# A change to a kernel

A Trainium2 kernel in raw Bass. Each change is traced through the code before it is run; then its result is given, and at the end why.

## The inputs

From the reference program:

~~~python
D_MODEL = 1024
BATCH = 1
SEQ = 512
DEPTH = 4
DEC_BATCH = 8
DEC_SEQ = 8
PAST_LEN = 1024
PAGE_SIZE = 128
N_MIXERS = 3
N_A_LAYERS = (DEPTH + 2) // 3
N_B_LAYERS = (DEPTH + 1) // 3
N_C_LAYERS = DEPTH // 3
A_HEAD = 64
A_HEADS = D_MODEL // A_HEAD
A_DECAY_LORA = 64
A_ICLR_LORA = 64
A_GATE_LORA = 128
A_GN_EPS = 64e-5
A_N_MIX = 6
B_HEAD = 64
B_HEADS = D_MODEL // B_HEAD
Q_BLOCK = 128
C_WIDTH = 3
D_FF = 2816
FFN_WIDTH = 3
RMS_EPS = 1e-6
POOL_NUM = 5
POOL_DEN = 4
kernel_name = "hybrid_rwkv7_fox_shortconv_convffn_step"
~~~

The reference program's inputs, by name, type and shape:

~~~text
x_prompt: float32 [1, 512, 1024]
x_sample: float32 [8, 8, 1024]
state_wkv: float32 [2, 8, 16, 64, 64]
state_shift: float32 [2, 8, 1024]
cache_k: float32 [1, 80, 128, 16, 64]
cache_v: float32 [1, 80, 128, 16, 64]
cache_logf: float32 [1, 80, 128, 16]
state_conv_mix: float32 [1, 8, 2, 1024]
state_conv_ffn: float32 [4, 8, 2, 2816]
page_table: int32 [8, 8]
norm_mix_g: float32 [4, 1024]
norm_ffn_g: float32 [4, 1024]
a_mu: float32 [2, 6, 1024]
a_w_rkv: float32 [2, 3, 1024, 1024]
a_w0: float32 [2, 1024]
a_w1: float32 [2, 1024, 64]
a_w2: float32 [2, 64, 1024]
a_a0: float32 [2, 1024]
a_a1: float32 [2, 1024, 64]
a_a2: float32 [2, 64, 1024]
a_g1: float32 [2, 1024, 128]
a_g2: float32 [2, 128, 1024]
a_k_k: float32 [2, 1024]
a_k_a: float32 [2, 1024]
a_r_k: float32 [2, 16, 64]
a_lnx_g: float32 [2, 1024]
a_lnx_b: float32 [2, 1024]
a_w_out: float32 [2, 1024, 1024]
b_w_in: float32 [1, 1024, 4112]
b_f_bias: float32 [1, 16]
b_q_norm_g: float32 [1, 64]
b_k_norm_g: float32 [1, 64]
b_w_out: float32 [1, 1024, 1024]
c_w_in: float32 [1, 1024, 3072]
c_conv_w: float32 [1, 3, 1024]
c_w_out: float32 [1, 1024, 1024]
f_w_up: float32 [4, 1024, 5632]
f_conv_w: float32 [4, 3, 2816]
f_conv_b: float32 [4, 2816]
f_w_down: float32 [4, 2816, 1024]
~~~

## The kernel

This version passes the check below. Parts that the changes do not touch are left out, as marked.

~~~python
from contextlib import ExitStack
import numpy as np
import concourse.bass as bass
from concourse import mybir
F32 = mybir.dt.float32
F32R = mybir.dt.float32r
I32 = mybir.dt.int32
ALU = mybir.AluOpType
ACT = mybir.ActivationFunctionType
AX = mybir.AxisListType
P = 128
D = 1024
KD = D // P
TP = 512
NS, TS = 8, 8
TSN = NS * TS
T = TP + TSN
# ... lines 18 to 22 left out
CH = 8
# ... lines 24 to 53 left out
def const_columns():
    where, at = {}, 0
    for name, w in (("ones", P), ("ident", P), ("heads", P), ("neg", P), ("identr", P), ("negr", P), ("m8", TSN),
                    ("seq", NS), ("negn", NS * TS), ("qm", TS), ("hs", 30), ("h16", 16), ("s64", TSN), ("hq4", 4),
# ... lines 58 to 61 left out
CONS, NCON = const_columns()
# ... lines 63 to 68 left out
DECAY = float(np.exp(-0.5))
# ... lines 70 to 78 left out
def build_program(nc, I, O, mixers=MIXERS):
# ... lines 80 to 82 left out
    with ctx:
# ... lines 84 to 86 left out
        def sb(name, shape, dt=F32):
            return at(name, shape, dt, m.take(4 * int(np.prod(shape))))
# ... lines 89 to 92 left out
        xh, xl = sb("xh", [KD, T], F32R), sb("xl", [KD, T], F32R)
# ... lines 94 to 96 left out
        ones, ident, heads = (con[:, CONS[k][0]:CONS[k][0] + P] for k in ("ones", "ident", "heads"))
# ... lines 98 to 120 left out
        lf = at("lf", [T], F32, b.take(4 * T))
        nlf = at("nlf", [TP], F32, b.take(4 * TP))
        fq = at("fq", [4, 16], F32, b.take(4 * 64))
        col = at("col", [64], F32, b.take(256))
        pgs = at("pgs", [64], I32, b.take(256))
        KR = 6
        kp = at("kp", [KR, D], F32, b.take(4 * KR * D))
# ... lines 128 to 132 left out
        at_pm = b.take(4 * (8 * P + TSN))
        pm, lfp = at("pm", [8 * P + TSN], F32, at_pm), at("lfp", [8, NS, 16], F32, at_pm)
# ... lines 135 to 143 left out
        vp = at("vp", [KR, D], F32, kv_.take(4 * KR * D))
        ft = at("ft", [8 * P], F32, kv_.take(32 * P))
        vtn = at("vtn", [D], F32, kv_.take(4 * D))
# ... lines 147 to 171 left out
        lora2 = at("lora2", [2 * D], F32, a2.take(8 * D))
# ... lines 173 to 197 left out
        s_mm = sem("s_mm")
        s_ev = [sem("s_ev0"), sem("s_ev1")]
# ... lines 200 to 208 left out
        (b_hsq, b_hsm, b_hrt, b_hrc, b_hn, b_f, b_ft, b_fe, b_nl, b_pr, b_ms, b_pg, b_lfp, b_out, b_vtp, b_vts,
# ... lines 210 to 224 left out
        plan, c, n = {}, 0, 0
        conv0, hist_of, rows, loads = {}, {}, 0, 0
        NRES = 0
        NCONST = 3
        for layer, (kind, idx) in enumerate(mixers):
            names = []
# ... lines 231 to 237 stand in the diff
                names += [("out", 8, 8)]
            names += [("up", 44, 44), ("down", 24, 8)]
            for name, nch, ntile in names:
                ph = Ph()
                ph.c0, ph.nch, ph.n0, ph.ntile = c, nch, n, ntile
                ph.res = NRES
# ... lines 244 to 248 left out
                plan[layer, name] = ph
                c, n = c + nch, n + ntile
        NCHUNK = c
        n_norm, row0, raw_norm, in_place = {}, {}, {}, {}
        q = r0 = 0
        for layer, (kind, _) in enumerate(mixers):
            if kind != "n":
                n_norm[layer, "mix"] = q
                q += 1
                if kind == "a":
                    row0[layer, "mix"] = r0
                    r0 += len(MIX) * KD
                else:
                    raw_norm[layer, "mix"] = len(raw_norm)
            n_norm[layer, "ffn"] = q
            q += 1
            raw_norm[layer, "ffn"] = len(raw_norm)
# ... lines 266 to 271 left out
        def norm_behind(layer, name):
            nxt = (layer, "ffn") if name == "out" else (layer + 1, "mix")
            if nxt not in raw_norm:
                return None
            return PC["gm" if nxt[1] == "mix" else "gf", nxt[0]], raw_norm[nxt]
        def turns(n):
            return n // 2 + 1
        block = ctx.enter_context(nc.Block())
        def weights_in(sp, first, last):
            def load(c, i=0):
                if not isinstance(i, int) or c >= RAWS:
                    sp.wait_ge(s_lo, i * RAWS + c - RAWS + 1)
                src = I["w"][c] if isinstance(i, int) else I["w"][bass.ds(i * RAWS + c, 1)].rearrange("o p c -> p (o c)")
                sp.dma_start(raw[:, c % RAWS], src.rearrange("p (k c) -> p k c", c=P)).then_inc(s_raw[c % RAWS], 16)
# ... lines 286 to 290 left out
            if n > 1:
                with sp.Fori(0, n) as i:
# ... lines 293 to 298 left out
        def split_hi(act, c, i=0, step=0):
# ... lines 300 to 302 left out
            if c >= SPL:
                act.wait_ge(s_mm, i * step + c - SPL + 1)
            act.activation(wh[:, c % SPL], raw[:, c % RAWS], ACT.Copy).then_inc(s_hi, 1)
# ... lines 306 to 311 left out
        def chunk_mm(pe, c, n, rh, rl, k0=0, nk=CH, first=True, last=True, i=0, cstep=0, nstep=0, row_ready=None,
                     row_used=None, between=None):
            pe.wait_ge(s_lo, i * cstep + c + 1)
            if first:
                pe.wait_ge(s_ev[n % 2], i * (nstep // 2) + turns(n))
            for k in range(nk):
                if between is not None and k == nk // 2:
                    between()
                if row_ready is not None:
                    pe.wait_ge(row_ready[0], row_ready[1] + k)
                for a in range(2):
                    out = pst(n % 2, a * HT, (a + 1) * HT)
                    rhs_h, rhs_l = rh[:, k0 + k, a * HT:(a + 1) * HT], rl[:, k0 + k, a * HT:(a + 1) * HT]
                    w_h, w_l = wh[:, c % SPL, k], wl[:, c % SPL, k]
                    pe.matmul(out, w_h, rhs_h, start=(first and k == 0), stop=False)
                    pe.matmul(out, w_h, rhs_l, start=False, stop=False)
                    mm = pe.matmul(out, w_l, rhs_h, start=False, stop=(last and k == nk - 1))
                if row_used is not None and k < nk - 1:
                    mm.then_inc(row_used, 1)
            mm.then_inc(s_mm, 1)
# ... lines 332 to 335 left out
        def norm_act(act, q, to):
            act.activation(warm[:], eps[:], ACT.Sqrt)
            act.wait_ge(s_squ, KD + q * (2 + KD))
            act.activation(to[:], pst(STAT), ACT.Sqrt, bias=eps[:], scale=1.0 / D).then_inc(s_rs, 1)
        def raw_hi(act, g, k, i=0):
# ... lines 341 to 343 left out
            act.activation(xh[:, bass.ds(i * 4 + k, 1)], x[:, bass.ds(i * 4 + k, 1)], ACT.Copy,
                           scale=par[:, bass.ds(i * 4 + gain + k, 1)]).then_inc(s_gh, 1)
        def raw_lo(dve, g, k, i=0):
# ... lines 347 to 350 left out
            dve.scalar_tensor_tensor(xl[:, bass.ds(i * 4 + k, 1)], x[:, bass.ds(i * 4 + k, 1)],
                                     par[:, bass.ds(i * 4 + gain + k, 1)],
                                     xh[:, bass.ds(i * 4 + k, 1)].bitcast(F32), ALU.mult, ALU.subtract)\
# ... lines 354 to 368 left out
        def rounds(eng, n, ph, flat_=False):
            if flat_ or ph.c0 + ph.nch == NCHUNK:
# ... lines 371 to 374 left out
        def res_act(act, ph, per, g=None, place=None):
            r = ph.res
            act.wait_ge(s_squ, squ0(r))
            act.activation(sq[:, 1], x[:, 0], ACT.Copy, scale=0.0).then_inc(s_sq, 1)
            for i in rounds(act, 2, ph, place is not None):
                for j in range(4):
                    for e in range(per - 1):
                        split_hi(act, ph.c0 + per * j + e + 2, i, 4 * per)
# ... lines 383 to 386 left out
                    n = ph.n0 + j
                    act.wait_ge(s_ev[n % 2], i * 2 + turns(n) + 1)
# ... lines 389 to 393 left out
                    split_hi(act, ph.c0 + per * j + per + 1, i, 4 * per)
        def res_dve(dve, ph, per, g=None, place=None):
            for i in rounds(dve, 2, ph, place is not None):
                for j in range(4):
                    for e in range(per - 1):
                        split_lo(dve, ph.c0 + per * j + e + 2, i, 4 * per)
# ... lines 400 to 402 left out
                    n = ph.n0 + j
                    dve.wait_ge(s_mm, i * 4 * per + ph.c0 + per * (j + 1))
                    row = x[:, bass.ds(i * 4 + j, 1)]
                    dve.tensor_tensor(row, row, pst(n % 2).rearrange("p (o t) -> p o t", o=1), ALU.add)\
                        .then_inc(s_ev[n % 2], 1)
                    if g is not None and (place is None or i * 4 + j == KD - 1):
                        raw_lo(dve, g, j, i)
                    split_lo(dve, ph.c0 + per * j + per + 1, i, 4 * per)
        def last_squares(pe, r):
            add_squares(pe, 1, sq0(r) + 1 + KD, stop=True)
        def res_pe(pe, ph, per, rh, rl, ready, row_ready=None, g=None, place=None):
# ... lines 414 to 418 left out
            for i in rounds(pe, 2, ph, place is not None):
                for j in range(4):
                    used = s_gu if place is not None and i * 4 + j == KD - 1 else None
                    for e, (k0, nk) in enumerate(parts):
                        chunk_mm(pe, ph.c0 + per * j + e, ph.n0 + j, rh, rl, k0, nk, e == 0, e == per - 1,
# ... lines 424 to 431 left out
        def first_chunk(pe, c, n, q, e):
            chunk_mm(pe, c, n, xh, xl, row_ready=(s_gl, KD * e + 1), between=lambda: last_squares(pe, q - 1))
# ... lines 434 to 441 left out
        def up_act(act, layer):
            ph = plan[layer, "up"]
            fb, fw, up = PC["fb", layer], PC["fw", layer], conv0[layer, "up"]
            with act.Fori(0, KF // 2) as i:
                for u in range(2):
                    c, n, p = ph.c0 + 2 * u, ph.n0 + 2 * u, up + u
                    split_hi(act, c + 2, i, 4)
                    act.wait_ge(s_ev[n % 2], i * 2 + turns(n) + 1)
# ... lines 450 to 455 left out
                    act.wait_ge(s_ev[(n + 1) % 2], i * 2 + turns(n + 1) + 1)
                    act.activation(hh[:, bass.ds(i * 2 + u, 1)], one(hf[:]), ACT.Copy).then_inc(s_hh, 1)
        def up_dve(dve, layer):
            ph = plan[layer, "up"]
            fw, up = PC["fw", layer], conv0[layer, "up"]
            with dve.Fori(0, KF // 2) as i:
                for u in range(2):
                    c, n, p = ph.c0 + 2 * u, ph.n0 + 2 * u, up + u
                    dve.wait_ge(s_mm, i * 4 + c + 1)
                    dve.wait_ge(s_pad, i * 2 + p + 1)
                    by_norm(dve, lambda part: hist(gate[:, u], part), lambda part: tok(pst(n % 2), part), rstd[:])\
                        .then_inc(s_ev[n % 2], 1)
# ... lines 468 to 479 left out
                    dve.wait_ge(s_mm, i * 4 + c + 2)
                    dve.wait_ge(s_sr, i * 2 + p + 1)
                    dve.tensor_tensor(tok(hf[:], 0), hist(conv[:, u], 0), tok(pst((n + 1) % 2), 0), ALU.mult)
                    dve.tensor_tensor(tok(hf[:], 1), hist(conv[:, u], 1), tok(pst((n + 1) % 2), 1),
                                      ALU.mult).then_inc(s_ev[(n + 1) % 2], 1)
# ... lines 485 to 489 left out
        def conv_pool(pool, layer, name, e):
            ph, r0, load = plan[layer, name], conv0[layer, name], hist_of[layer, name]
# ... lines 492 to 496 left out
            with pool.Fori(0, (KF if name == "up" else KD) // 2) as i:
                for u in range(2):
                    n, r = ph.n0 + per * u + per - 2, r0 + u
# ... lines 500 to 505 left out
                    pool.wait_ge(s_ev[n % 2], i * per + turns(n) + 1)
# ... lines 507 to 510 left out
        def convmix_act(act, layer):
            ph, fw, r0 = plan[layer, "in"], PC["cw", 0], conv0[layer, "in"]
            with act.Fori(0, 2) as i:
                for j in range(4):
                    c, n, r, u = ph.c0 + 3 * j, ph.n0 + 3 * j, r0 + j, j % 2
                    split_hi(act, c + 2, i, 12)
                    split_hi(act, c + 3, i, 12)
                    act.wait_ge(s_ev[(n + 1) % 2], i * 6 + turns(n + 1) + 1)
                    act.activation(conv[:, u, 2:GW], gate[:, u, 0:GW - 2], ACT.Copy,
                                   scale=par[:, bass.ds(i * 4 + fw + j, 1)]).then_inc(s_t0, 1)
                    split_hi(act, c + 4, i, 12)
                    act.wait_ge(s_ev[(n + 2) % 2], i * 6 + turns(n + 2) + 1)
                    act.activation(hh[:, bass.ds(i * 4 + j, 1)], one(hf[:]), ACT.Copy).then_inc(s_hh, 1)
        def convmix_dve(dve, layer):
            ph, fw, r0 = plan[layer, "in"], PC["cw", 0], conv0[layer, "in"]
            with dve.Fori(0, 2) as i:
                for j in range(4):
                    c, n, r, u = ph.c0 + 3 * j, ph.n0 + 3 * j, r0 + j, j % 2
                    dve.wait_ge(s_mm, i * 12 + c + 1)
                    dve.tensor_tensor(sq[:, u], pst(n % 2), rs2[:], ALU.mult).then_inc(s_ev[n % 2], 1)
                    split_lo(dve, c + 2, i, 12)
                    dve.wait_ge(s_mm, i * 12 + c + 2)
                    dve.wait_ge(s_pad, i * 4 + r + 1)
                    dve.wait_ge(s_ev[n % 2], i * 6 + turns(n) + 1)
# ... lines 535 to 537 left out
                    mul.then_inc(s_ev[(n + 1) % 2], 1)
# ... lines 539 to 550 left out
                    dve.wait_ge(s_mm, i * 12 + c + 3)
# ... lines 552 to 555 left out
                    mul.then_inc(s_ev[(n + 2) % 2], 1)
# ... lines 557 to 560 left out
        def rows_pe(pe, ph, q, e, per):
            for c in range(per):
                if c == 0:
                    first_chunk(pe, ph.c0, ph.n0, q, e)
                else:
                    chunk_mm(pe, ph.c0 + c, ph.n0 + c, xh, xl)
            with pe.Fori(0, ph.nch // per - 1) as i:
                for c in range(per, 2 * per):
                    chunk_mm(pe, ph.c0 + c, ph.n0 + c, xh, xl, i=i, cstep=per, nstep=per)
        def bank(n, w=512):
            return ps[:, n * 512:n * 512 + w]
# ... lines 572 to 574 left out
        def a_norm_act(act, layer, j):
            q = n_norm[layer, "mix"]
            act.activation(warm[:], eps[:], ACT.Sqrt)
            act.wait_ge(s_squ, KD + q * (2 + KD))
            act.activation(rstd[:], pst(STAT), ACT.Sqrt, bias=eps[:], scale=1.0 / D).then_inc(s_rs, 1)
# ... lines 580 to 589 left out
        def a_norm_dve(dve, layer, j):
            q, col_ = n_norm[layer, "mix"], PC["gm", layer]
# ... lines 592 to 609 left out
        def mix_rows_dve(dve, layer, j, n):
            r0 = row0[layer, "mix"] + n * KD
            def lo(k):
                dve.wait_ge(s_xh, r0 + k + 1)
                dve.tensor_tensor(xl[:, k], xt[:, k % 2], xh[:, k].bitcast(F32), ALU.subtract).then_inc(s_xl, 1)
# ... lines 615 to 623 left out
        def mix_rows_act(act, layer, j, n):
            r0 = row0[layer, "mix"] + n * KD
            for k in range(KD):
# ... lines 627 to 629 left out
                elif n:
                    before = plan[layer, MIX[n - 1][0]]
                    act.wait_ge(s_mm, before.c0 + before.nch)
                act.activation(xh[:, k], xt[:, k % 2], ACT.Copy).then_inc(s_xh, 1)
        def mixes(eng, layer, j, mix_rows, chunk):
            mix_rows(eng, layer, j, 0)
            for n, (name, _) in enumerate(MIX):
                ph = plan[layer, name]
# ... lines 638 to 641 left out
        def mix_chunk_dve(dve, ph, n, name, k):
            split_lo(dve, ph.c0 + k + 2)
        def mix_chunk_act(act, ph, n, name, k):
            m_ = ph.n0 + k
            split_hi(act, ph.c0 + k + 2)
            act.wait_ge(s_mm, ph.c0 + k + 1)
# ... lines 648 to 651 left out
            elif name == "a1":
                op = act.activation(la[64:P], pst(m_ % 2)[64:P], ACT.Copy)
            else:
                op = act.activation(rkv[:, n * KD + k], pst(m_ % 2), ACT.Copy)
            op.then_inc(s_ev[m_ % 2], 1)
        def mix_pe(pe, layer, n):
            ph = plan[layer, MIX[n][0]]
            r0 = row0[layer, "mix"] + n * KD
            for k in range(ph.nch):
                chunk_mm(pe, ph.c0 + k, ph.n0 + k, xh, xl, row_ready=(s_xl, r0 + 1) if k == 0 else None,
                         row_used=a_row if k == ph.nch - 1 and n + 1 < len(MIX) else None)
        class Bat:
# ... lines 664 to 678 left out
            def per(self, c0):
# ... lines 680 to 779 left out
        def prep_pool(pool, B, piece):
            sl = slots[B.s]
            if piece == 0 and B.prompt:
                after(pool, a_z, B.cnt(2, 0))
                pool.tensor_copy(w2s[:].unsqueeze(1), lora2[:, 0:D].rearrange("p (k c) -> p k c", c=P)[:, B.at(0)])\
# ... lines 785 to 882 left out
        def inv_act(act, B, k, part):
# ... lines 884 to 890 left out
            act.activation(flat(sl[to][:]), bank(bk), ACT.Copy).then_inc(a_e, 1)
# ... lines 892 to 950 left out
        def chain_act(act, B, g, part):
            sl, n = slots[B.s], B.tile(NCK, g + 1)
            if part == 0:
                act.wait_ge(a_cx, n)
                act.activation(xb[:], bank(5, CT), ACT.Copy).then_inc(a_xe, 1)
            if part == 1:
                act.wait_ge(a_cu, n)
                act.activation(ust[:], bank(6, CT), ACT.Copy).then_inc(a_ue, 1)
            if part == 2:
                act.wait_ge(a_cs2, n)
                to = sst[:, (g + 1) % 2:(g + 1) % 2 + 1] if g < NCK - 1 else wkvo[:, B.at(0)]
                act.activation(to, bank(5)[:, CT:2 * CT].unsqueeze(1), ACT.Copy, scale=sl["p"][:, g, CT - 1:CT])\
                    .then_inc(a_s, 1)
                if g == NCK - 1:
                    act.wait_ge(a_co, n)
                    act.activation(B.row(rkv, 0), bank(4).rearrange("p (c t) -> p c t", t=CT), ACT.Copy)\
# ... lines 967 to 1059 left out
        def seq_act(act, j, B):
            for n in range(2):
                act.wait_ge(a_qx, 2 * j + n + 1)
                act.activation(xtq[:, 0, 4 * n:4 * n + 4], pair_cols(n, 0), ACT.Copy).then_inc(a_qxt, 1)
            act.wait_ge(a_qU, j + 1)
            act.activation(flat(usq[:, 0]), bank(3), ACT.Copy).then_inc(a_qus, 1)
            act.wait_ge(a_qo, j + 1)
            for n in range(2):
                oe = act.activation(rkv[:, 4 * n:4 * n + 4, TP:T], pair_cols(n, 1), ACT.Copy)
# ... lines 1069 to 1094 left out
        def gn_pe(pe, j):
# ... lines 1096 to 1112 left out
            for n in range(KD):
# ... lines 1114 to 1116 left out
                for a_ in range(2):
                    mm = pe.matmul(pst(2 + n % 2, a_ * HT, (a_ + 1) * HT), lora2[:, D + n * P:D + (n + 1) * P],
                                   sg[:, a_ * HT:(a_ + 1) * HT], start=True, stop=True)
                mm.then_inc(a_gr, 1)
        def gn_act(act, j):
            g = KD * j
            act.wait_ge(a_g, j + 1)
            act.activation(mean16[0:16], pst(3)[0:16], ACT.Copy, scale=1.0 / 64).then_inc(a_gm, 1)
# ... lines 1125 to 1131 left out
            for n in range(KD):
                act.wait_ge(a_gd, 3 * (g + n + 1))
                act.activation(xh[:, n], rkv[:, n], ACT.Copy).then_inc(a_gx, 1)
        def gn_dve(dve, j):
            g = KD * j
            dve.wait_ge(a_g, j + 1)
            dve.tensor_copy(spread16[0:16], ident[0:16, 0:16].unsqueeze(2).to_broadcast([16, 16, 64]))\
# ... lines 1139 to 1144 left out
            def lo(n):
                dve.wait_ge(a_gx, g + n + 1)
                dve.tensor_tensor(xl[:, n], rkv[:, n], xh[:, n].bitcast(F32), ALU.subtract).then_inc(a_gl, 1)
# ... lines 1148 to 1161 left out
        def a_pe(pe, layer, j):
            for n in range(len(MIX)):
                mix_pe(pe, layer, n)
            for n in range(2):
                last = plan[layer, MIX[-1][0]].n0 - n
                pe.wait_ge(s_ev[last % 2], turns(last) + 1)
            rwkv(pe, j, inv_pe, chain_pe, prep_pe, seq_pe)
            gn_pe(pe, j)
            res_pe(pe, plan[layer, "out"], 1, xh, xl, None, (a_gl, KD * j + 1), norm_behind(layer, "out"),
                   in_place[layer])
        def a_act(act, layer, j):
# ... lines 1173 to 1188 left out
            res_act(act, plan[layer, "out"], 1, norm_behind(layer, "out"), in_place[layer])
        def a_dve(dve, layer, j):
            a_norm_dve(dve, layer, j)
            mixes(dve, layer, j, mix_rows_dve, mix_chunk_dve)
            dve.wait_ge(s_mm, plan[layer, MIX[-1][0]].c0 + 1)
            rwkv(dve, j, inv_dve, no_chain, prep_dve, seq_dve)
            gn_dve(dve, j)
            res_dve(dve, plan[layer, "out"], 1, norm_behind(layer, "out"), in_place[layer])
        def a_pool(pool, layer, j):
            pool.wait_ge(s_mm, plan[layer, MIX[-1][0]].c0 + 1)
            pool.wait_ge(a_ld, 64 * (j + 1))
            rwkv(pool, j, inv_pool, no_chain, prep_pool, seq_pool)
        NQ = 2 * KD
        def proj_act(act, layer):
            ph = plan[layer, "qkvg"]
            for u in range(NQ):
                c, n = ph.c0 + 2 * u, ph.n0 + 2 * u
                split_hi(act, c + 2)
                act.wait_ge(s_ev[n % 2], turns(n) + 1)
                act.activation(qn[:, u % 2], qk[:, u], ACT.Square).then_inc(b_hsq, 1)
                split_hi(act, c + 3)
                act.wait_ge(b_hsm, u + 1)
# ... lines 1211 to 1216 stand in the diff
        def proj_dve(dve, layer):
            ph = plan[layer, "qkvg"]
            def head_norm(u):
                g = qg8[:] if u < KD else par[:, PC["kg", 0]:PC["kg", 0] + 1]
                dve.wait_ge(b_hrt, u + 1)
                dve.reciprocal(rn[:, u % 2], rn[:, u % 2]).then_inc(b_hrc, 1)
                dve.wait_ge(b_hrc, u + 1)
                dve.scalar_tensor_tensor(qk[:, u], qk[:, u], g, rn[:, u % 2], ALU.mult, ALU.mult).then_inc(b_hn, 1)
            for u in range(NQ):
                c, n = ph.c0 + 2 * u, ph.n0 + 2 * u
                dve.wait_ge(s_mm, c + 1)
                dve.tensor_tensor(qk[:, u], pst(n % 2), rstdb[:], ALU.mult).then_inc(s_ev[n % 2], 1)
                split_lo(dve, c + 2)
                if u:
                    head_norm(u - 1)
                dve.wait_ge(s_mm, c + 2)
                dve.tensor_tensor(vg[:, u], pst((n + 1) % 2), rstdb[:], ALU.mult).then_inc(s_ev[(n + 1) % 2], 1)
                split_lo(dve, c + 3)
            head_norm(NQ - 1)
        def proj_pe(pe, layer):
# ... lines 1237 to 1247 stand in the diff
                for a in range(2):
                    mm = pe.matmul(pst(3, a * HT, (a + 1) * HT), heads, qn[:, u % 2, a * HT:(a + 1) * HT],
                                   start=True, stop=True)
                mm.then_inc(b_hsm, 1)
        def forget_act(act, layer):
            ph = plan[layer, "f"]
            split_hi(act, ph.c0 + 2)
            t = qn[0:16, 0]
            act.wait_ge(s_ev[ph.n0 % 2], turns(ph.n0) + 1)
            act.activation(lf[0:16], lf[0:16], ACT.Identity,
                           bias=par[0:16, PC["fbias", 0]:PC["fbias", 0] + 1]).then_inc(b_f, 1)
            act.wait_ge(b_f, 1)
            act.activation(t, lf[0:16], ACT.Abs).then_inc(b_f, 1)
            act.wait_ge(b_f, 2)
# ... lines 1262 to 1271 stand in the diff
            dve.tensor_tensor(lf[0:16], pst(ph.n0 % 2)[0:16], rstdb[0:16], ALU.mult).then_inc(s_ev[ph.n0 % 2], 1)
            split_lo(dve, ph.c0 + 2)
            dve.memset(nlf[:], 0.0)
            dve.memset(rn[0:16, 0], 1.0).then_inc(b_pr, 1)
            dve.wait_ge(b_f, 4)
            dve.scalar_tensor_tensor(lf[0:16], lf[0:16], 0.0, qn[0:16, 0], ALU.min, ALU.subtract).then_inc(b_pr, 1)
# ... lines 1278 to 1294 stand in the diff
            return U // 4, ORDER[U % 4]
        def ccol(k):
            return con[:, CONS[k][0]:CONS[k][0] + CONS[k][1]]
        def ucol(U, k):
            at_ = 8 * (U % 2) + 2 * k
            return col[:, at_:at_ + 2]
# ... lines 1301 to 1306 left out
        def load_weights(sp, c):
            sp.wait_ge(s_lo, c - RAWS + 1)
            sp.dma_start(raw[:, c % RAWS], I["w"][c].rearrange("p (k c) -> p k c", c=P)).then_inc(s_raw[c % RAWS], 16)
        def page_of(sp, s, p):
            k = s * 8 + p
            return bass.ds(sp.value_load(pgs[0:1, k:k + 1], min_val=0, max_val=I["cache_v"].shape[0] - 1), 1)
        def load_pair(sp, s, g, dst, src, sems, used):
            n = 4 * s + g
            if n >= KR // 2:
                sp.wait_ge(used, n - KR // 2 + 1)
            for e in range(2):
                at_ = 2 * (n % (KR // 2)) + e
                sp.dma_start(dst[:, at_:at_ + 1], src[page_of(sp, s, 2 * g + e)].rearrange("o p d -> p o d"))\
                    .then_inc(sems[at_], 16)
        def load_keys(sp, s, g):
            load_pair(sp, s, g, kp, I["cache_k"].rearrange("g p k r -> g p (k r)"), b_kd, b_ks)
        def load_values(sp, s, g):
            load_pair(sp, s, g, vp, I["cache_v"], b_vd, b_vu)
# ... lines 1325 to 1331 stand in the diff
            for c in range(first + RAWS, last):
                load_weights(sp, c)
                for k in range(k, min(k + 5, 8 * NS)):
                    sp.dma_start(lfp[:, k % 8, k // 8], I["cache_logf"][page_of(sp, k // 8, k % 8)]
                                 .rearrange("o r h -> r (o h)")).then_inc(b_lfp, 16)
                k = min(k + 1, 8 * NS)
# ... lines 1338 to 1344 stand in the diff
                    if what == "k" and t < NS and 4 * t + g >= KR // 2:
                        load_keys(sp, t, g)
                    if what == "v" and t >= 0:
                        load_values(sp, t, g)
            return last
        def prompt_scores(pe, U):
            i, n = unit_of(U)
            nk = (n + 1) * P
            if U == 0:
                pe.wait_ge(b_nl, 1)
# ... lines 1355 to 1358 left out
            for e in range(2):
                for h, r in enumerate(half):
                    pick, neg = ("ident", "neg") if e == h else ("identr", "negr")
                    pe.matmul(bank(h)[:, nk - P:nk], ccol(pick)[r], ccol(neg)[r], start=False, stop=False)
            for h, r in enumerate(half):
                k = 64 * h + 2 * i + h
                mm = pe.matmul(bank(h, nk), ident[r, k:k + 1].to_broadcast([64, P]), nlf[r, 0:nk], start=False, stop=True)
            mm.then_inc(b_s, 1)
        def prompt_turn(pe, U, h):
# ... lines 1368 to 1371 left out
            for m in range(n + 1):
                mm = pe.transpose(bank(2)[:, m * P:(m + 1) * P], sc[:, U % 2, h, m * P:(m + 1) * P], ident)
            mm.then_inc(b_tp, 1)
        def turn_values(pe, i):
            pe.wait_ge(b_pt, 8 * i + 2 if i == 0 else 8 * i)
            for n in range(4):
                mm = pe.transpose(bank(2)[:, n * P:(n + 1) * P], vg[:, i, n * P:(n + 1) * P], ident)
# ... lines 1379 to 1410 left out
        def sample_new_keys(pe, s):
            pe.wait_ge(b_pts, 3 * s + 3)
            for b_ in range(2):
                for a_ in range(4):
                    n = 2 * a_ + b_
                    pe.matmul(bank(7, TSN)[quad(a_)], qz[:, n], qk[:, KD + n, TP:T], start=(b_ == 0), stop=False,
                              skip_group_check=True)
            for a_ in range(4):
                mm = pe.matmul(bank(7, TSN)[quad(a_)], flat3(nfn)[:, quad(a_)], ident[:, 0:TSN],
                               start=False, stop=True, skip_group_check=True)
            mm.then_inc(b_nc, 1)
        def sample_turn(pe, s, r):
# ... lines 1423 to 1425 left out
            if r < 2:
                for p in range(4):
                    at_ = (4 * r + p) * P
                    mm = pe.transpose(bank(7)[:, p * P:(p + 1) * P], pm[:, at_:at_ + P], ident)
            else:
                mm = pe.transpose(bank(7)[0:TSN, 0:P], pm[:, 8 * P:8 * P + TSN], ident)
# ... lines 1432 to 1450 left out
                               start=False, stop=True, skip_group_check=True)
            mm.then_inc(b_vs, 1)
        def sample_gather(pe, s):
            pe.wait_ge(b_pn, s + 2)
            out = bank(4)[:, 256:320].rearrange("p (a b q) -> p b a q", b=2, q=TS)
            for b_ in range(2):
# ... lines 1457 to 1469 stand in the diff
            pe.wait_ge(b_ff, 4)
            pe.matmul(bank(4)[0:TSN, 128:144], ccol("m8")[0:TSN], col[0:TSN, 32:48], start=True, stop=False)
            pe.matmul(bank(4)[0:TSN, 128:144], ccol("s64"), hsel[:], start=False, stop=True).then_inc(b_pre, 1)
            for n in range(KD):
                mm = pe.transpose(ps[0:TSN, 2560 + n * P:2560 + (n + 1) * P], vg[:, n, TP:T], ident)
            mm.then_inc(b_pre, 1)
            pe.wait_ge(b_zn, 2)
            pe.matmul(bank(4)[:, 160:168], zn[0:TSN].rearrange("p a b -> p (a b)"), ccol("seq")[0:TSN],
# ... lines 1478 to 1480 left out
            for i in range(NS + 1):
# ... lines 1482 to 1512 left out
                for u in range(4):
# ... lines 1514 to 1520 left out
                        prompt_turn(pe, U, 1)
                    b_piece(u)
                    if U < NU:
                        prompt_values(pe, U)
                        if u == 3 and i + 1 < KD:
                            turn_values(pe, i + 1)
            sample_gather(pe, NS - 1)
        def fox_act(act):
            act.dma_start(O["logf"], lf[0:16]).then_inc(b_out, 16)
            act.dma_start(O["k"], qk[:, KD:]).then_inc(b_out, 16)
            act.dma_start(O["v"], vg[:, 0:KD]).then_inc(b_out, 16)
            def values(i):
                act.wait_ge(b_vtp, i + 1)
                act.activation(vts_of(i).rearrange("p a b -> p (a b)"), bank(2), ACT.Copy).then_inc(b_vts, 1)
            def exp(U, h):
                _, n = unit_of(U)
# ... lines 1537 to 1542 left out
            def turn(U, h):
                _, n = unit_of(U)
                act.wait_ge(b_tp, 2 * U + h + 1)
                act.activation(pt[:, h, 0:n + 1].rearrange("p a b -> p (a b)"), bank(2, (n + 1) * P), ACT.Copy)\
                    .then_inc(b_pt, 1)
            def sample_exp(s):
                act.wait_ge(b_nb, s + 1)
                act.activation(pm[:], ps[:, 2560:2560 + 8 * P + TSN], ACT.Exp, bias=col[:, 49:50],
                               accum_out=col[:, 50:51]).then_inc(b_sex, 1)
            def sample_turn_act(s, r):
                act.wait_ge(b_ptp, 3 * s + r + 1)
                if r < 2:
                    op = act.activation(pts[:, 4 * r:4 * r + 4].rearrange("p a b -> p (a b)"), bank(7), ACT.Copy)
                else:
                    op = act.activation(pts[0:TSN, 8], bank(7, P)[0:TSN], ACT.Copy)
# ... lines 1558 to 1562 left out
            act.activation(vtn[0:TSN], ps[0:TSN, 2560:2560 + D], ACT.Copy).then_inc(b_f, 1)
# ... lines 1564 to 1583 left out
            for k in range(KD):
                act.activation(xh[:, k], qk[:, k], ACT.Copy).then_inc(b_oxh, 1)
        def fox_dve(dve):
# ... lines 1587 to 1598 left out
            def sample_newest():
                dve.wait_ge(b_pre, 3)
                dve.tensor_copy(fn[0:TSN], bank(4)[0:TSN, 128:144]).then_inc(b_zn, 1)
                dve.wait_ge(b_zn, 1)
                dve.tensor_tensor(zn[0:TSN], fn[0:TSN].unsqueeze(2).to_broadcast([TSN, 16, TS]),
                                  ccol("qm")[0:TSN].unsqueeze(1).to_broadcast([TSN, 16, TS]), ALU.mult)\
# ... lines 1605 to 1628 left out
            def queries(s):
# ... lines 1630 to 1639 left out
                c0 = CONS["negn"][0] + s * TS
                dve.tensor_tensor(nfn[0:TSN], con[0:TSN, c0:c0 + TS].unsqueeze(1).to_broadcast([TSN, 16, TS]),
                                  fn[0:TSN].unsqueeze(2).to_broadcast([TSN, 16, TS]), ALU.subtract).then_inc(b_qb, 1)
            def sample_max(s):
                dve.wait_ge(b_nc, s + 1)
                dve.wait_ge(b_ks, 4 * s + 4)
                dve.tensor_reduce(col[:, 48:49], ps[:, 2560:2560 + 8 * P + TSN], AX.X, ALU.max, negate=True)\
                    .then_inc(b_nx, 1)
                dve.wait_ge(b_nx, 2 * s + 1)
                dve.tensor_tensor(col[:, 52:53], col[:, 48:49], fqn[:, s:s + 1], ALU.subtract).then_inc(b_nx, 1)
                dve.wait_ge(b_nx, 2 * s + 2)
                dve.tensor_tensor(col[:, 49:50], col[:, 52:53], fqn[:, s:s + 1], ALU.add).then_inc(b_nb, 1)
            def sample_sum(s):
                dve.wait_ge(b_sex, s + 2)
                dve.reciprocal(col[:, 51:52], col[:, 50:51]).then_inc(b_src, 1)
            def sample_normal(s):
# ... lines 1656 to 1659 left out
                dve.scalar_tensor_tensor(om[:], bank(4, 256).rearrange("p (j c) -> p j c", c=64), col[:, 51:52],
# ... lines 1661 to 1690 left out
                        normal(U + 1)
                    if u == 0 and s >= 1:
                        sample_gate(s - 1)
            sample_normal(NS - 1)
            sample_gate(NS - 1)
            for k in range(KD):
# ... lines 1697 to 1703 stand in the diff
            pool.wait_ge(b_ms, 2)
            pool.memset(nfn[64:P], 0.0).then_inc(b_ms, 1)
            pool.wait_ge(b_ms, 3)
            pool.memset(qz[:], 0.0).then_inc(b_ms, 1)
            pool.wait_ge(b_ms, 4)
            for s in range(NS):
# ... lines 1710 to 1712 left out
                pool.tensor_copy(sel[:], ident[:, 16 * s:16 * s + 16].unsqueeze(2).to_broadcast([P, 16, TS]))\
                    .then_inc(b_sl, 1)
        @block.sync
        def _(sp):
            done = 0
            for layer, (kind, idx) in enumerate(mixers):
                if kind == "b":
                    done = fox_sp(sp, layer, done)
            weights_in(sp, done, NCHUNK)
        @block.tensor
        def _(pe):
            pe.wait_ge(s_const, 16 * NCONST)
            for k in range(KD):
                add_squares(pe, k % 2, k + 1, start=(k == 0), stop=(k == KD - 1))
            for layer, (kind, idx) in enumerate(mixers):
# ... lines 1728 to 1736 stand in the diff
                    rows_pe(pe, plan[layer, "in"], n_norm[layer, "mix"], raw_norm[layer, "mix"], 12)
                    res_pe(pe, plan[layer, "out"], 1, hh, hl,
                           (s_hl, conv0[layer, "in"] + KD), g=norm_behind(layer, "out"))
                rows_pe(pe, plan[layer, "up"], n_norm[layer, "ffn"], raw_norm[layer, "ffn"], 4)
                res_pe(pe, plan[layer, "down"], len(down_chunks()), hh, hl,
                       (s_hl, conv0[layer, "up"] + KF), g=norm_behind(layer, "down"))
# ... lines 1743 to 1750 left out
        def _(act):
# ... lines 1752 to 1759 left out
            act.wait_ge(s_ev[0], 1)
            act.wait_ge(s_const, 16 * NCONST)
            for layer, (kind, idx) in enumerate(mixers):
                if kind in "ab" and hist_done(layer):
                    act.wait_ge(s_co, 16 * hist_done(layer))
                if kind == "a":
# ... lines 1766 to 1773 stand in the diff
                    history_in(act, layer, "in", I["conv_mix"])
                    norm_act(act, n_norm[layer, "mix"], rstd)
                    convmix_act(act, layer)
                    history_out(act, layer, "in", O["conv_mix"])
                    res_act(act, plan[layer, "out"], 1, norm_behind(layer, "out"))
                history_in(act, layer, "up", I["conv_ffn"][layer])
                norm_act(act, n_norm[layer, "ffn"], rstd)
                up_act(act, layer)
                history_out(act, layer, "up", O["conv_ffn"][layer])
                res_act(act, plan[layer, "down"], len(down_chunks()), norm_behind(layer, "down"))
            last = plan[depth - 1, "down"]
            for n in range(last.n0 + KD - 2, last.n0 + KD):
                act.wait_ge(s_ev[n % 2], turns(n) + 1)
# ... lines 1787 to 1792 left out
        def _(dve):
            dve.memset(gneps[:], GN_EPS)
            dve.memset(eps[:], RMS_EPS)
            for b in range(2):
                dve.memset(free[:, 2 * b:2 * b + 1], 0.0).then_inc(s_ev[b], 1)
# ... lines 1798 to 1801 left out
            dve.wait_ge(s_const, 16 * NCONST)
            dve.tensor_scalar(qg8[:], par[:, PC["qg", 0]:PC["qg", 0] + 1], 64.0 ** -0.5, None, ALU.mult)
            split_lo(dve, 0)
            split_lo(dve, 1)
            for layer, (kind, idx) in enumerate(mixers):
                if kind == "a":
# ... lines 1808 to 1815 stand in the diff
                    norm_dve(dve, n_norm[layer, "mix"], rstd)
                    dve.tensor_tensor(rs2[:], rstd[:], rstd[:], ALU.mult).then_inc(s_r2, 1)
                    dve.wait_ge(s_r2, 1)
                    convmix_dve(dve, layer)
                    res_dve(dve, plan[layer, "out"], 1, norm_behind(layer, "out"))
                norm_dve(dve, n_norm[layer, "ffn"], rstd)
                up_dve(dve, layer)
                res_dve(dve, plan[layer, "down"], len(down_chunks()), norm_behind(layer, "down"))
        @block.gpsimd
        def _(pool):
            for layer, (kind, idx) in enumerate(mixers):
# ... lines 1827 to 1830 left out
                if kind == "c":
                    conv_pool(pool, layer, "in", raw_norm[layer, "mix"])
                conv_pool(pool, layer, "up", raw_norm[layer, "ffn"])
def rows(a):
    a = np.asarray(a)
    return np.ascontiguousarray(a.T.reshape(-1, P, a.shape[0]).transpose(1, 0, 2))
def unrows(a):
    return np.ascontiguousarray(a.transpose(1, 0, 2).reshape(-1, a.shape[2]).T)
def cols(v):
    return np.asarray(v).reshape(-1, P).T
def tiles(w):
    k, m = w.shape
    return np.asarray(w).reshape(k // P, P, m // P, P).transpose(2, 1, 0, 3)
def pack(a):
    w = np.zeros((sum(KINDS[k] + FFN_CHUNKS for k, _ in MIXERS), P, CH, P), np.float32)
    at = 0
    def put(*chunks):
        nonlocal at
        for c in chunks:
            w[at, :, 0:c.shape[1]] = c
            at += 1
    for layer, (kind, j) in enumerate(MIXERS):
        if kind == "a":
            for n in range(3):
                put(*tiles(a["a_w_rkv"][j, n]))
            put(*tiles(a["a_g1"][j]))
            lora = tiles(np.concatenate([a["a_w1"][j], a["a_a1"][j]], 1))
# ... lines 1858 to 1867 stand in the diff
            for n in range(KD):
                put(t[KD + n], t[2 * KD + n], t[n])
            put(*tiles(a["c_w_out"][j]))
        t = tiles(a["f_w_up"][layer])
        for n in range(KF):
            put(t[n], t[KF + n])
        t = tiles(a["f_w_down"][layer])
        for n in range(KD):
            put(*[t[n][:, k:k + nk] for k, nk in down_chunks()])
    where, npar = params()
    par = np.zeros((P, npar), np.float32)
# ... lines 1879 to 1881 left out
    for layer in range(DEPTH):
# ... lines 1883 to 1891 left out
    for name, v in (("qg", "b_q_norm_g"), ("kg", "b_k_norm_g")):
        put_par(name, 0, np.tile(a[v][0], 2))
    par[0:16, where["fbias", 0]] = np.asarray(a["b_f_bias"][0])
    x = np.concatenate([a["x_prompt"].reshape(TP, D), a["x_sample"].reshape(TSN, D)])
    return dict(
        masks=masks(),
        lora2=np.stack([np.concatenate([np.concatenate([a["a_w2"][j], a["a_a2"][j]]), a["a_g2"][j]], 1)
                        for j in range(2)]),
        shift=np.stack([rows(v) for v in np.asarray(a["state_shift"])]),
        wkv=np.ascontiguousarray(np.asarray(a["state_wkv"]).reshape(2, NS, KD, 2, 64, 64)
                                 .transpose(0, 3, 5, 2, 1, 4).reshape(2, P, KD, NS, 64)),
        pages=np.asarray(a["page_table"]).reshape(1, -1),
        cache_k=np.ascontiguousarray(np.asarray(a["cache_k"][0]).reshape(-1, P, KD, P).transpose(0, 3, 2, 1)),
        cache_v=np.asarray(a["cache_v"][0]).reshape(-1, P, D), cache_logf=np.asarray(a["cache_logf"][0]),
        x=rows(x), w=w.reshape(-1, P, CH * P), params=par, consts=constants(),
        conv_ffn=np.stack([rows(c.reshape(2 * NS, FF)) for c in np.asarray(a["state_conv_ffn"])]),
        conv_mix=rows(np.asarray(a["state_conv_mix"]).reshape(2 * NS, D)),
    )
def constants():
    c = np.zeros((P, NCON), np.float32)
    p, f = np.arange(P)[:, None], np.arange(P)[None, :]
    tok, tok2, q = np.arange(P)[:, None], np.arange(TSN)[None, :], np.arange(TS)[None, :]
    values = dict(
        ones=np.ones((P, P)), ident=p == f,
        heads=p // 64 == f // 64,
        neg=np.where(f > p, NEG, 0),
        identr=(p + 64) % P == f,
        negr=np.where(f > (p + 64) % P, NEG, 0),
        m8=(p // TS == tok2 // TS) & (p <= tok2),
        seq=p // TS == f[:, 0:NS],
        negn=np.where((p // TS == tok2 // TS) & (p % TS <= tok2 % TS), 0, NEG),
        qm=p % TS == q,
        h16=p % 16 == f[:, 0:16],
        s64=p // 16 == f[:, 0:TSN] // TS,
# ... lines 1926 to 1933 left out
def masks():
    c = np.zeros((P, NMASK), np.float32)
    t, u = np.arange(P)[:, None] % CT, np.arange(CT)[None, :]
    values = dict(ist=t == u, seqm=t // TS == np.arange(NS)[None, :])
    for n, block, chunk in ((0, SB, CT), (1, TS, TS)):
        near, within = t // block == u // block, t // chunk == u // chunk
        values |= {f"d{n}": (t > u) & near, f"dt{n}": (u > t) & near, f"ak{n}": (u > t) & within,
                   f"r{n}": (t <= u) & within,
                   f"scan{n}": np.broadcast_to(np.arange(TP) % chunk != 0, (P, TP))}
# ... lines 1943 to 1947 left out
def outputs():
    return dict(x=((P, KD, T), "float32"), conv_ffn=((DEPTH, P, KF, 2 + 2 * NS), "float32"),
                conv_mix=((P, KD, 2 + 2 * NS), "float32"), k=((P, KD, T), "float32"), v=((P, KD, T), "float32"),
                logf=((16, T), "float32"), shift=((2, P, KD, 1 + NS), "float32"), wkvp=((2, P, KD, 64), "float32"),
                wkvs=((2, P, KD, NS, 64), "float32"))
# ... lines 1953 to 1957 left out
def kernel(**inputs):
# ... lines 1959 to 1961 left out
    arrays = pack({k: np.asarray(v) for k, v in inputs.items()})
    ins = {k: nc.dram_tensor(f"in_{k}", a.shape, mybir.dt.from_np(a.dtype), kind="ExternalInput").ap()
           for k, a in arrays.items()}
    outs = {k: nc.dram_tensor(f"out_{k}", shape, mybir.dt.from_np(np.dtype(dt)), kind="ExternalOutput").ap()
# ... lines 1966 to 1975 left out
    shift = np.stack([unrows(s) for s in r["shift"]])
    wkvp = r["wkvp"].reshape(2, 2, 64, KD, 64).transpose(0, 3, 1, 4, 2).reshape(2, 1, 2 * KD, 64, 64)
    wkvs = r["wkvs"].reshape(2, 2, 64, KD, NS, 64).transpose(0, 4, 3, 1, 5, 2).reshape(2, NS, 2 * KD, 64, 64)
    def heads(a):
        return np.ascontiguousarray(a.reshape(a.shape[:-1] + (16, 64))[None])
    return tuple(np.ascontiguousarray(o) for o in (
        xp, xs, wkvp, shift[:, 0:1], wkvs, shift[:, 1:], heads(kp), heads(vp), fp[None], heads(ks), heads(vs),
        fs[None], mp[None], ms[None], np.stack(cp), np.stack(cs)))
~~~

## The check

Each version is built for the chip and then run in the instruction-level simulator with its race detector on. The run must end, and the outputs must be finite and agree with the reference within bounds. A version can fail by a data race, a semaphore race, a deadlock, NaN or inf, wrong values, a read of memory that it has not written, or a refusal by the build. The simulator fills memory that was never written with NaN and refuses most reads of bytes that still belong to an earlier tile. The race detector takes semaphore waits and drains, with what follows from them, as order. Queue order serves between TensorE's matmuls and transposes, except in the row-tile case below; on another engine it does not order a compute instruction's write after an earlier compute instruction's read, whatever the distance. It also counts as data races, when nothing orders them, two engines on one PSUM bank and 32-partition quadrant, reads included; two matmuls from different row tiles of one tiling mode into one bank and quadrant; and two Pool instructions in which different Q7 cores both read or both write the same 16 partitions, the cores being counted from each operand's start partition. A wait on an engine's compute instruction covers its earlier compute instructions. Most reads of SBUF or PSUM bytes last written under another tensor's name are refused, padding included.

## Change 1, to the kernel above

~~~diff
--- before.py
+++ after.py
@@ -231,7 +231,7 @@
             if kind == "a":
                 names += [("r", 8, 8), ("k", 8, 8), ("v", 8, 8), ("g1", 1, 1), ("w1", 1, 1), ("a1", 1, 1)]
             elif kind == "b":
-                names += [("qkvg", 32, 32), ("f", 1, 1)]
+                names += [("f", 1, 1), ("qkvg", 32, 32)]
             elif kind == "c":
                 names += [("in", 24, 24)]
             if kind != "n":
@@ -1211,6 +1211,8 @@
                 if u >= 2:
                     act.wait_ge(b_hn, u - 1)
                 act.activation(rn[:, u % 2], pst(3), ACT.Sqrt, bias=eps[:], scale=1.0 / 64).then_inc(b_hrt, 1)
+                if u == 2:
+                    forget_out(act)
                 if u >= KD:
                     act.wait_ge(s_ev[(n + 1) % 2], turns(n + 1) + 1)
                     act.activation(vg[:, u], vg[:, u], ACT.Sigmoid)
@@ -1237,11 +1239,10 @@
             ph = plan[layer, "qkvg"]
             for u in range(NQ):
                 c, n = ph.c0 + 2 * u, ph.n0 + 2 * u
-                if u == 0:
-                    first_chunk(pe, c, n, n_norm[layer, "mix"], raw_norm[layer, "mix"])
-                else:
-                    chunk_mm(pe, c, n, xh, xl)
+                chunk_mm(pe, c, n, xh, xl)
                 chunk_mm(pe, c + 1, n + 1, xh, xl)
+                if u == 2:
+                    forget_turn(pe)
                 pe.wait_ge(b_hsq, u + 1)
                 if u:
                     pe.wait_ge(b_hrt, u)
@@ -1262,10 +1263,12 @@
             act.activation(t, t, ACT.Exp, scale=-1.0).then_inc(b_f, 1)
             act.wait_ge(b_f, 3)
             act.activation(t, t, ACT.Ln, bias=1.0).then_inc(b_f, 1)
+        def forget_out(act):
             act.wait_ge(b_ft, 5)
+            act.activation(col[0:TSN, 32:48], bank(4)[0:TSN, 64:80], ACT.Copy).then_inc(b_fe, 1)
             act.activation(fq[:].rearrange("p a b -> p (a b)"), bank(4, 64), ACT.Copy, scale=-1.0).then_inc(b_fe, 1)
             act.wait_ge(b_ft, 6)
-            act.activation(nlf[64:80], bank(7)[64:80], ACT.Copy).then_inc(b_nl, 1)
+            act.activation(nlf[64:80], bank(5)[64:80], ACT.Copy).then_inc(b_nl, 1)
         def forget_dve(dve, layer):
             ph = plan[layer, "f"]
             dve.wait_ge(s_mm, ph.c0 + 1)
@@ -1278,17 +1281,16 @@
             dve.wait_ge(b_pr, 2)
             dve.tensor_tensor_scan(nlf[0:16], rn[0:16, 0, 0:TP], lf[0:16, 0:TP], 0.0, ALU.mult, ALU.subtract)\
                 .then_inc(b_pr, 1)
-            dve.wait_ge(b_ft, 5)
-            dve.tensor_copy(col[0:TSN, 32:48], bank(3)[0:TSN, 0:16]).then_inc(b_fe, 1)
         def forget_pe(pe, layer):
             ph = plan[layer, "f"]
-            chunk_mm(pe, ph.c0, ph.n0, xh, xl)
+            first_chunk(pe, ph.c0, ph.n0, n_norm[layer, "mix"], raw_norm[layer, "mix"])
+        def forget_turn(pe):
             pe.wait_ge(b_pr, 3)
             for n in range(4):
                 pe.transpose(bank(4)[:, 16 * n:16 * n + 16], nlf[0:16, n * P:(n + 1) * P],
                              ident[0:16, 0:16]).then_inc(b_ft, 1)
-            pe.transpose(bank(3)[0:TSN, 0:16], lf[0:16, TP:T], ident[0:16, 0:16]).then_inc(b_ft, 1)
-            pe.matmul(bank(7)[64:80], ident[0:16, 0:16], nlf[0:16], start=True, stop=True).then_inc(b_ft, 1)
+            pe.transpose(bank(4)[0:TSN, 64:80], lf[0:16, TP:T], ident[0:16, 0:16]).then_inc(b_ft, 1)
+            pe.matmul(bank(5)[64:80], ident[0:16, 0:16], nlf[0:16], start=True, stop=True).then_inc(b_ft, 1)
         NU = 4 * KD
         ORDER = [0, 1, 2, 3]
         def unit_of(U):
@@ -1325,7 +1327,7 @@
         def fox_sp(sp, layer, done):
             first, last = plan[layer, "qkvg"].c0 + 2 * KD, plan[layer, "out"].c0 + SPL + RAWS
             weights_in(sp, done, first + RAWS)
-            sp.wait_ge(s_mm, plan[layer, "qkvg"].c0 + 1)
+            sp.wait_ge(s_mm, plan[layer, "f"].c0 + 1)
             sp.dma_start(pgs[0:1], I["pages"]).then_inc(b_pg, 16)
             sp.wait_ge(b_pg, 16)
             k = 0
@@ -1338,7 +1340,7 @@
                 if c == last - 9:
                     for g in range(KR // 2):
                         load_keys(sp, 0, g)
-            sp.wait_ge(s_mm, plan[layer, "f"].c0 + 1)
+            sp.wait_ge(s_mm, plan[layer, "qkvg"].c0 + 4 * KD)
             for s in range(NS + 1):
                 for what, t, g in (("k", s, 0), ("v", s - 1, 0), ("k", s, 1), ("v", s - 1, 1), ("k", s, 2),
                                    ("v", s - 1, 2), ("v", s - 1, 3), ("k", s, 3)):
@@ -1457,13 +1459,16 @@
                 mm = pe.matmul(out[:, b_], om[:, 2 * b_:2 * b_ + 2].rearrange("p j c -> p (j c)"),
                                ccol("qa").rearrange("p (a q) -> p a q", q=TS), start=True, stop=True)
             mm.then_inc(b_stp, 1)
-        def fox_pe(pe):
+        def fox_pe(pe, last_tile):
             pe.wait_ge(b_lfp, 16 * 64)
+            pe.wait_ge(b_hrt, NQ)
             for p in range(8):
                 mm = pe.transpose(bank(5 + p // 4)[:, p % 4 * P:(p % 4 + 1) * P],
                                   lfp[:, p].rearrange("p s h -> p (s h)"), ident)
                 if p % 4 == 3:
                     mm.then_inc(b_pre, 1)
+            for n in range(last_tile - 1, last_tile + 1):
+                pe.wait_ge(s_ev[n % 2], turns(n) + 1)
             turn_values(pe, 0)
             prompt_scores(pe, 0)
             pe.wait_ge(b_fe, 2)
@@ -1697,7 +1702,7 @@
                 dve.wait_ge(b_oxh, k + 1)
                 dve.tensor_tensor(xl[:, k], qk[:, k], xh[:, k].bitcast(F32), ALU.subtract).then_inc(b_oxl, 1)
         def fox_pool(pool, layer):
-            pool.wait_ge(s_mm, plan[layer, "f"].c0 + 1)
+            pool.wait_ge(s_mm, plan[layer, "qkvg"].c0 + 4 * KD)
             pool.memset(vtn[64:P], 0.0).then_inc(b_ms, 1)
             pool.wait_ge(b_ms, 1)
             pool.memset(pts[64:P, 8], 0.0).then_inc(b_ms, 1)
@@ -1728,9 +1733,9 @@
                 if kind == "a":
                     a_pe(pe, layer, idx)
                 if kind == "b":
+                    forget_pe(pe, layer)
                     proj_pe(pe, layer)
-                    forget_pe(pe, layer)
-                    fox_pe(pe)
+                    fox_pe(pe, plan[layer, "qkvg"].n0 + 4 * KD - 1)
                     res_pe(pe, plan[layer, "out"], 1, xh, xl, None, (b_oxl, 1), norm_behind(layer, "out"),
                            in_place[layer])
                 if kind == "c":
@@ -1766,8 +1771,8 @@
                     a_act(act, layer, idx)
                 if kind == "b":
                     norm_act(act, n_norm[layer, "mix"], rstdb)
+                    forget_act(act, layer)
                     proj_act(act, layer)
-                    forget_act(act, layer)
                     fox_act(act)
                     res_act(act, plan[layer, "out"], 1, norm_behind(layer, "out"), in_place[layer])
                 if kind == "c":
@@ -1808,8 +1813,8 @@
                     a_dve(dve, layer, idx)
                 if kind == "b":
                     norm_dve(dve, n_norm[layer, "mix"], rstdb)
+                    forget_dve(dve, layer)
                     proj_dve(dve, layer)
-                    forget_dve(dve, layer)
                     fox_dve(dve)
                     res_dve(dve, plan[layer, "out"], 1, norm_behind(layer, "out"), in_place[layer])
                 if kind == "c":
@@ -1858,10 +1863,10 @@
             put(*lora, *lora)
             put(*tiles(a["a_w_out"][j]))
         elif kind == "b":
+            put(*tiles(np.concatenate([a["b_w_in"][j, :, 4 * D:], np.zeros((D, P - 16), np.float32)], 1)))
             t = tiles(a["b_w_in"][j, :, 0:4 * D])
             for n in range(2 * KD):
                 put(t[n], t[2 * KD + n])
-            put(*tiles(np.concatenate([a["b_w_in"][j, :, 4 * D:], np.zeros((D, P - 16), np.float32)], 1)))
             put(*tiles(a["b_w_out"][j]))
         else:
             t = tiles(a["c_w_in"][j])
~~~

### Trace

1. Hunks, in order.
 - Names: tile and chunk order becomes f, then qkvg.
 - proj_act: calls `forget_out` at u == 2.
 - proj_pe: plain `chunk_mm` at u == 0, and `forget_turn` at u == 2.
 - forget_act is split; `forget_out` now also does the col[0:64, 32:48] copy, from bank 4, and reads nlf[64:80] from bank 5.
 - forget_dve loses that copy and its b_ft wait.
 - forget_pe does only the first chunk; its transposes move to `forget_turn` (banks 4 and 5).
 - fox_sp: two s_mm waits change.
 - fox_pe: new waits on b_hrt NQ and on s_ev of the last two tiles.
 - fox_pool: its s_mm wait changes.
 - Dispatch order on PE, ACT and DVE: the forget part goes before the projection.
 - pack: the f weights go before the qkvg weights.

2. Numbering. With mixers in the order a, b, c, a, layer 0 uses 35+44+8 = 87 tiles and 27+8+44+24 = 103 chunks. So f is chunk 103, tile 87; qkvg is chunks 104..135, tiles 88..119; out starts at chunk 136 as before. `pack` puts f first, so weights match names. Before the change, qkvg began at odd tile 87; now it begins at even 88. All users take n % 2 and turns(n) from ph.n0, and the total is unchanged, so later parities hold.

3. Splits. `forget_act` does split_hi(105), then proj does 106, 107 at u = 0, 120, 121 at u = 7 and 136, 137 at u = 15. DVE's split_lo follows the same list. The sequence is gapless.

4. SP. `first` becomes 104+16 = 120, and the middle loop makes 16+SPL trips instead of 17+SPL. Each trip issues five lfp pages, so 64 pages need 13 trips; enough. `sp.wait_ge(s_mm, plan[layer, "f"].c0 + 1)` is 104, the same number as the former qkvg.c0+1. The later wait is 104+32 = 136, meaning chunk 135 is done, also the old number. Pool's wait is the same 136.

5. Can the forget part deadlock at the head? PE runs f, DVE waits s_mm >= 104, writes lf, and increments s_ev. ACT, after split_hi(105), waits that s_ev and runs b_f to 4. DVE then moves b_pr to 2 and 3. PE, at u == 2, waits `b_pr, 3`, which needs nothing from the projection. ACT's `forget_out` follows Sqrt u = 2, whose b_hsm comes after `forget_turn` on PE, so b_ft 5 and 6 are met. No cycle.

6. Shared scratch qn[0:16, 0] and rn[0:16, 0]. Does Square at u = 0 overwrite t while DVE still reads it? ACT waits `s_ev[n % 2], turns(n) + 1`, incremented by DVE's qk[:, 0] product, which is issued after the forget reads. A wait on that instruction covers them. The Sqrt into rn[:, 0] comes later on ACT still. Ordered.

7. PSUM. Banks 4 and 5 receive the transposes and the 16-row matmul; the projection's tiles use pst(0), pst(1) and pst(3). pst's definition is left out, but bank 4 was already a target in forget. If banks 4 and 5 are the STAT space, its ACT read precedes the s_rs on which norm_dve, and hence b_pr 3, rests. ACT reads bank 4 after b_ft 5 while the sixth PE instruction targets bank 5: different banks. The PSUM page of the Trainium skill makes bank and quadrant the unit of collision, so nothing meets there.

8. fox_pe. The lfp transposes enter banks 5 and 6. `pe.wait_ge(b_hrt, NQ)` waits for ACT's sixteenth Sqrt, and the nlf read of bank 5 was earlier on ACT, so both are covered. `turn_values` on bank 2 and `prompt_scores` on banks 0 and 1 follow the s_ev waits for tiles 118 and 119. Settled by those lines.

9. b_fe: both increments now come from ACT, still reaching 2 for `pe.wait_ge(b_fe, 2)`. The col copy lands in ACT's first increment. Fox_dve's waits are in left-out lines.

10. What did the old position of forget order implicitly? On DVE, forget_dve came after `head_norm(NQ - 1)`. So the old ACT wait on f's s_ev, and the old PE wait on b_pr 3, each covered every write of qk in the projection, head norms included. Both are now early, so each reader of qk needs another line.

11. PE as reader. The s_ev wait on tile 119 is DVE's vg product at u = 15. DVE's order there is: qk[:, 15] product, split_lo, head_norm(14), vg product, split_lo, head_norm(15). So heads 0..14 are covered; 15 is not. prompt_scores(0) concerns i = 0, presumably qk 0 and 8 (its operand lines are left out). Before the sample work, PE waits `b_zn, 2`, incremented by fox_dve after head_norm(15). PE looks covered.

12. ACT as reader. fox_act begins, with no wait printed or omitted before it:
`act.dma_start(O["logf"], lf[0:16])`, then `act.dma_start(O["k"], qk[:, KD:])`.
That reads qk[:, 8..15]. The last trip of proj_act, u = 15, runs `act.wait_ge(b_hn, u - 1)`, i.e. 14, so heads 0..13. It then does Sqrt with b_hrt to 16, skips forget_out (u is not 2), waits s_ev of tile 119, and does Sigmoid. The s_ev wait extends cover to head_norm(14).

13. DVE's head_norm(15) waits `b_hrt, 16`, does the reciprocal, waits b_hrc 16, and writes `qk[:, u]` with u = 15, incrementing b_hn to 16. ACT waits for no b_hn of 15 or 16 before the DMA. The dispatch is now `proj_act(act, layer)` immediately followed by `fox_act(act)`; formerly forget_act's s_ev wait stood between them. Does anything hold head_norm(15) until after the DMA's read? It needs only ACT's Sqrt, which precedes the DMA issue and says nothing of its completion. So the write of qk[:, 15] and the DMA read of the same bytes are unordered in both directions.

14. Other start-up DMAs: lf is final after b_f and b_pr, which ACT reaches through DVE's s_ev. vg[:, 0:8] is covered by the tile 119 wait. Only the k output is exposed. Depending on timing it could also output a raw, unnormalised k slab for heads 14 and 15.

15. Weighing: numbering, slots, banks and progress close. The missing order between `act.dma_start(O["k"], qk[:, KD:])` and the last head_norm holds on every schedule, since no semaphore chain joins them. The forecast is that the race detector reports a data race on qk in SBUF; a wrong k output is possible but ranks after it.

Verdict before the run: it fails with a data race (chance of passing: 4 in 100).

### Result

The version failed with a data race.

~~~text
RaceCondition: Single-core race (core 0)
WRITE(qk_73) without proper synchronization with prior op READ(qk_73) that updates b_out to 32, but this WRITE only waited on b_out >= 0. The prior op is SDMA packets on HWDGE queue of Activation (qActDynamicHW) engines 0,1,2,3,4,5,6,7,8,9,10,11,12,13,14,15 (#14 on engine 0).
Prior Instruction I-28580 : ACT DMACopy out=[dt.float32@out_k_set:[[4608, 128], [1, 4608]]] in=[dt.float32@qk_73_set+4608:[[9216, 128], [1, 4608]]] queue=qActDynamicHW mode=Copy oob_is_err=True cce_op=AluOpType.bypass single_packet=False ant_dge_precooked=True  update:S[b_out]+=16
Current Instruction I-32621 : DVE TensorScalarPtr wait:S[b_hrc]>=16 out=[dt.float32@qk_73_set+8640:[[9216, 128], [1, 576]]] in=[dt.float32@qk_73_set+8640:[[9216, 128], [1, 576]], dt.float32@par_56_set+625:[[651, 128], [1, 1]], dt.float32@rn_82_set+576:[[1152, 128], [1, 576]]] op0=AluOpType.mult reverse0=False op1=AluOpType.mult reverse1=False apply_transpose=False is_tensor_scalar_addr=False is_scalar_tensor_tensor=True is_tensor_tensor_scan=False negate_second_output=False  update:S[b_hn]++1
~~~

## Trying a fix

Steps 12 and 13 found it: I-28580 is the ACT DMA of `qk[:, KD:]`, and I-32621 is `head_norm(15)` writing slab 15 (8640 = 15 * 576), with no wait on `b_out`. The early `forget_act` dispatch removed the cover. ACT needs `b_hn` at `NQ`; waiting at the head of `fox_act` also covers its later work.

~~~diff
--- before.py
+++ after.py
@@ -1532,4 +1532,5 @@
             sample_gather(pe, NS - 1)
         def fox_act(act):
+            act.wait_ge(b_hn, NQ)
             act.dma_start(O["logf"], lf[0:16]).then_inc(b_out, 16)
             act.dma_start(O["k"], qk[:, KD:]).then_inc(b_out, 16)
~~~

`head_norm` increments `b_hn` once for each of 16 heads, so the wait places the k DMA after the last write of `qk`. No cycle arises: `head_norm(15)` needs `b_hrt` 16 and `b_hrc` 16, and ACT has issued its last Sqrt by then. PE reaches slab 15 through later DVE increments. The remaining risk is a left-out reader in `fox_dve` that leaned on the old forget order, which is likely covered. Chance of passing: 86 in 100.

The patched version passed the check.

The run confirms that `act.wait_ge(b_hn, NQ)` cures the race without undoing the reordering; the patched version was not run on a chip. At the head of `fox_act` it also holds back the logf DMA, which does not read `qk`, so its overlap with the last head norm is given up. The forecast's remark on PE and slab 15 guessed at left-out operands. The try's wording needs two corrections. `head_norm` runs once for each of the 16 slabs of `qk`, and a slab holds two heads, so `b_hn` counts slabs and not heads. The wait places the k DMA after the last head-norm write, not after the last write of `qk`: the end of `fox_act` copies `qk[:, k]` into `xh` for the out projection, which implies later writes of slabs 0 to 7 in left-out lines, and the k DMA does not read those slabs. No other printed line needs mending.

## Why change 1 failed

A wait on an engine's compute instruction covers its earlier compute instructions, by the check's text, which grants no cover for later ones. Before change 1, `forget_act` waited for f's `s_ev`, which DVE incremented after `head_norm(NQ - 1)`, so each norm was covered. The Trainium skill's architecture page calls unsynchronised access to the same memory a real hazard, so a chip could output an unnormalised last k slab (not run).

The trace in hindsight. The forecast was right. Steps 10, 12 and 13 decided it, and they hold: they asked what forget's old position had ordered and found where ACT's cover ended.

Step 2 took the mixer order from a left-out definition. Step 7 did not see `pst`, step 9 did not see fox_dve's waits, and step 11 guessed the operands of `prompt_scores`. The pass of the patched version, with one wait added, found no fault in these places, in the simulator alone.

To carry over. When a block is moved to an earlier place in an engine's program, list which accesses its waits, and the waits on its increments, used to cover. Then check for each later access to the same bytes, output DMAs included, that some remaining order covers the earlier accesses that it conflicts with.
